# A change to a kernel

A Trainium2 kernel in Tile for eight cores. Each change is traced through the code before it is run; then its result is given, and at the end why.

## The inputs

From the reference program:

~~~python
D_MODEL = 4096
BATCH = 1
SEQ = 256
DEPTH = 1
MLA_HEADS = 16
Q_LORA_RANK = 1024
KV_LORA_RANK = 512
QK_NOPE_DIM = 128
QK_ROPE_DIM = 64
QK_HEAD_DIM = QK_NOPE_DIM + QK_ROPE_DIM
V_HEAD_DIM = 128
MLA_WIDTH = MLA_HEADS * V_HEAD_DIM
ROPE_THETA = 10000.0
Q_BLOCK = 128
DIL_GROUPS = ((128, 1), (512, 4), (2048, 16))
N_DIL_GROUPS = 3
DSWA_HEADS_PER_GROUP = 8
DSWA_HEADS = N_DIL_GROUPS * DSWA_HEADS_PER_GROUP
DSWA_HEAD_DIM = 128
DSWA_QKV_WIDTH = DSWA_HEADS * DSWA_HEAD_DIM
DSWA_WIDTH = DSWA_HEADS_PER_GROUP * DSWA_HEAD_DIM
REL_BUCKETS = 32
REL_MAX_DISTANCE = 1024
DEEPNORM_ALPHA = (2.0 * DEPTH) ** 0.25
DEEPNORM_BETA = (8.0 * DEPTH) ** -0.25
LN_EPS = 1e-5
RMS_EPS = 1e-6
NEG_INF = -1e30
IN_SPLITS = (
    Q_LORA_RANK,
    KV_LORA_RANK + QK_ROPE_DIM,
    DSWA_QKV_WIDTH,
    DSWA_QKV_WIDTH,
    DSWA_QKV_WIDTH,
    MLA_WIDTH,
    DSWA_WIDTH,
    D_MODEL,
    D_MODEL,
)
IN_WIDTH = sum(IN_SPLITS)
DSWA_V_START = IN_OFFSETS[3]
~~~

The reference program's inputs, by name, type and shape, before any split over the cores:

~~~text
x: bfloat16 [1, 256, 4096]
emb_ln_g: bfloat16 [4096]
emb_ln_b: bfloat16 [4096]
rel_bias: bfloat16 [32, 24]
w_in: bfloat16 [1, 4096, 22080]
q_a_norm_g: bfloat16 [1, 1024]
w_q_b: bfloat16 [1, 1024, 3072]
kv_a_norm_g: bfloat16 [1, 512]
w_kv_b: bfloat16 [1, 512, 4096]
w_o_mla: bfloat16 [1, 2048, 4096]
w_o_dswa: bfloat16 [1, 1024, 4096]
w_out: bfloat16 [1, 4096, 4096]
ln_g: bfloat16 [1, 4096]
ln_b: bfloat16 [1, 4096]
~~~

## The kernel

This version passes the check below.

~~~python
import math
import numpy as np
import ml_dtypes
from concourse import mybir, bass
BF = mybir.dt.bfloat16
F32 = mybir.dt.float32
ACT = mybir.ActivationFunctionType
ALU = mybir.AluOpType
AX = mybir.AxisListType
EN = mybir.EngineType
CORES = ("core_a", "core_b", "hbm")
GROUP = [list(range(8))]
ALPHA = 2.0 ** 0.25
S, D = 256, 4096
O_KV, O_DQ, O_DK, O_DV = 1024, 1600, 4672, 7744
O_GM, O_GD, O_RM, O_RD = 10816, 12864, 13888, 17984
def input_shard_spec():
    return {
        "x": (None, None, CORES),
        "emb_ln_g": (CORES,),
        "emb_ln_b": (CORES,),
        "w_q_b": (None, None, CORES),
        "w_kv_b": (None, None, CORES),
        "w_o_mla": (None, None, CORES),
        "w_o_dswa": (None, None, CORES),
        "w_out": (None, None, CORES),
        "rel_bias": (None, CORES),
        "ln_g": (None, CORES),
        "ln_b": (None, CORES),
    }
def _bias_select():
    rel = np.arange(-255, 256)
    n = np.abs(rel)
    nf = np.maximum(n, 1).astype(np.float32)
    large = 8 + (np.log(nf / np.float32(8)) / np.float32(math.log(1024 / 8)) * np.float32(8)).astype(np.int32)
    large = np.minimum(large, 15)
    bucket = np.where(rel > 0, 16, 0) + np.where(n < 8, n, large)
    m = np.zeros((35, 511), np.float32)
    m[bucket, np.arange(511)] = 1.0
    for g, (w, dil) in enumerate(((128, 1), (512, 4), (2048, 16))):
        half = w // (2 * dil)
        ok = (n % dil == 0) & (n // dil <= half)
        m[32 + g] = ~ok
    return m.astype(ml_dtypes.bfloat16)
def _group_select():
    m = np.zeros((3, 24), np.float32)
    for h in range(24):
        m[h // 8, h] = -1e30
    return m.astype(ml_dtypes.bfloat16)
def _rope_table():
    pos = np.arange(S, dtype=np.float32)
    inv = (1.0 / (np.float32(10000.0) ** (np.arange(0, 64, 2, dtype=np.float32) / np.float32(64)))).astype(np.float32)
    ang = (pos[:, None] * inv[None, :]).astype(np.float32)
    c, s = np.cos(ang).T, np.sin(ang).T
    cos = np.concatenate([c, c, c, c], 0)
    sin = np.concatenate([s, -s, s, -s], 0)
    return np.stack([cos, sin], 1).astype(np.float32)
def kernel(tc, ins, outs):
    nc = tc.nc
    pid = nc.partition_id()
    v, sc, te, gp, sy = nc.vector, nc.scalar, nc.tensor, nc.gpsimd, nc.sync
    out = outs[0][0]
    x = ins["x"][0]
    win = ins["w_in"][0]
    c_sel = nc.inline_tensor(_bias_select(), "bias_select")
    c_grp = nc.inline_tensor(_group_select(), "group_select")
    c_rope = nc.inline_tensor(_rope_table(), "rope_table")
    eye = np.eye(128, dtype=np.float32)
    c_id = nc.inline_tensor(np.concatenate([eye, eye[::-1]], 1).astype(ml_dtypes.bfloat16), "ident_flip")
    toe = nc.dram_tensor("toeplitz", [3, 511], BF)
    with tc.sbuf_pool(name="lay", bufs=1) as lay, \
            tc.sbuf_pool(name="one", bufs=1) as one, \
            tc.sbuf_pool(name="wp", bufs=7) as wp, \
            tc.sbuf_pool(name="tmp", bufs=2) as tmp, \
            tc.psum_pool(name="acc", bufs=4) as accp, \
            tc.psum_pool(name="att", bufs=2) as attp, \
            tc.psum_pool(name="tp", bufs=2) as tpp, \
            tc.manual_schedule(engines={EN.PE, EN.SP, EN.Activation, EN.DVE}):
        def T(shape, dt, name):
            return one.tile(shape, dt, name=name)
        def L(shape, dt, name, offset):
            return lay.tile(shape, dt, name=name, offset=offset)
        streams = iter(range(99))
        def gather(dst, src):
            with tc.collective(replica_groups=GROUP, shared_outs=[dst], sems=1, stream="s%d" % next(streams)) as cc:
                (r,) = cc.sems
                inc = cc.remote_dma_broadcast_einops(dst, src, remote_sem=r, repeat="R p f -> S p R f")
                cc.wait_inc(r, inc, acquire=[dst])
        def after(inst, other):
            tc.add_manual_dep(inst.ins, other.ins.name,
                              mybir.DependencyInfo(mybir.DependencyClass.Sync, mybir.DependencyReason.DATA),
                              reason="bandwidth")
        xo = L([128, 2, 512], BF, "xo", 66336)
        rows = T([8, 128], BF, "rows")
        rows2 = T([12, 128], BF, "rows2")
        ident_flip = T([128, 256], BF, "ident_flip")
        ident, flip = ident_flip[:, 0:128], ident_flip[:, 128:256]
        sy.dma_start(out=xo[:, 0, :], in_=x[0:128, :])
        sy.dma_start(out=xo[:, 1, :], in_=x[128:256, :])
        sc.dma_start(out=ident_flip[:], in_=c_id[:, :])
        sc.dma_start(out=rows[0:4, :], in_=ins["emb_ln_g"][:].rearrange("(a b) -> a b", b=128))
        sc.dma_start(out=rows[4:8, :], in_=ins["emb_ln_b"][:].rearrange("(a b) -> a b", b=128))
        wqk = L([128, 4, 1600], BF, "wqk", 0)
        def load_wqk(k, n, cols):
            return sy.dma_start(out=wqk[:, k:k + n, cols], in_=win[bass.ds(pid * 512 + k * 128, n * 128), cols]
                                .rearrange("(k p) n -> p k n", p=128))
        load_wqk(0, 1, slice(0, 768))
        load_wqk(1, 1, slice(0, 768))
        def load_w(src, off, width, ks, kc, gates=(), later=None):
            res = []
            for i, k in enumerate(range(0, ks, kc)):
                t = wp.tile([128, kc, width], BF, name="w", tag="w")
                cols = src[k * 128:(k + kc) * 128, :] if off is None else src[k * 128:(k + kc) * 128, bass.ds(off, width)]
                d = sy.dma_start(out=t[:], in_=cols.rearrange("(k p) n -> p k n", p=128))
                for at, g in gates:
                    if at == i:
                        after(d, g)
                if later and later[0] == i:
                    later[1].append(d)
                res.append(t)
            return lambda k: res[k // kc][:, k % kc, :]
        warm = T([128, 512], BF, "warm")
        v.memset(warm[:], 0.0)
        wact = T([128, 1], F32, "wact")
        sc.activation(wact[:], warm[:, 0:1], ACT.Exp)
        def warm_up(widths):
            a = accp.tile([128, 512], F32, name="a", tag="acc")
            for width in widths:
                te.matmul(a[:, 0:width], warm[:, 0:128], warm[:, 0:width], start=True, stop=True)
        warm_up([512] * 7 + [256])
        stp = T([128, 2, 6], F32, "stp")
        for t in range(2):
            bn = v.bn_stats(stp[:, t, :], xo[:, t, :])
        stev = T([128, 8, 2, 6], F32, "stev")
        gather(stev[:].rearrange("p r t f -> p r (t f)"), stp[:].rearrange("p t f -> p (t f)"))
        after(load_wqk(2, 2, slice(0, 768)), bn)
        load_wqk(0, 2, slice(768, 1600))
        load_wqk(2, 2, slice(768, 1600))
        nhalf = T([128, 2], F32, "nhalf")
        gp.memset(nhalf[:], -0.5)
        onesf = T([128, 128], F32, "onesf")
        gp.memset(onesf[:], 1.0)
        onesb = T([128, 1], BF, "onesb")
        gp.memset(onesb[:], 1.0)
        rs = L([128, 8, 442], F32, "rs", 12800)
        gp.memset(rs[:, :, 384:416], 0.0)
        gwb = T([128, 13, 2], F32, "gwb")
        gp.memset(gwb[:, 12, :], 0.0)
        gcol = T([128, 21], F32, "gcol")
        gp.memset(gcol[:, 20:21], 1.0)
        own = T([128, 2, S], BF, "own")
        gp.memset(own[:], 0.0)
        for t in range(2):
            gp.tensor_copy(own[:, t, t * 128:(t + 1) * 128], ident)
        identf = T([128, 128], F32, "identf")
        gp.tensor_copy(identf[:], ident)
        prow = tpp.tile([128, 8], BF, name="prow", tag="tp")
        te.transpose(prow[:], rows[:], ident[0:8, 0:8])
        v.tensor_copy(gcol[:, 0:8], prow[:])
        xg = L([128, 2, 4, 258], BF, "xg", 62208)
        pxs = []
        v.tensor_copy(xg[:, 0, :, 256], gcol[:, 0:4])
        v.tensor_copy(xg[:, 0, :, 257], gcol[:, 4:8])
        gp.memset(xg[:, 1, :, 256:258], 0.0)
        for i in range(2):
            px = tpp.tile([128, 2, S], BF, name="px", tag="tp")
            for k in range(2):
                for t in range(2):
                    te.transpose(px[:, k, t * 128:(t + 1) * 128], xo[:, t, (2 * i + k) * 128:(2 * i + k + 1) * 128], ident)
            for k in range(2):
                sc.activation(xg[:, 0, 2 * i + k, 0:256], px[:, k, :], ACT.Copy, scale=gcol[:, 2 * i + k:2 * i + k + 1])
            pxs.append(px)
        def xg_low(i):
            for k in range(2):
                g = v.scalar_tensor_tensor(xg[:, 1, 2 * i + k, 0:256], pxs[i][:, k, :], gcol[:, 2 * i + k:2 * i + k + 1],
                                           xg[:, 0, 2 * i + k, 0:256], op0=ALU.mult, op1=ALU.subtract)
            return g
        xg_ready = xg_low(0)
        def bias_rows():
            pv = tpp.tile([3, 511], F32, name="pv", tag="tp")
            te.matmul(pv[:], hsel[:], sel[:], start=True, stop=True)
            vb = T([3, 511], BF, "vb")
            sc.copy(vb[:], pv[:])
            sc.dma_start(out=toe[:, :], in_=vb[:])
            prow = tpp.tile([128, 12], BF, name="prow", tag="tp")
            te.transpose(prow[:], rows2[:], ident[0:12, 0:12])
            v.tensor_copy(gcol[:, 8:20], prow[:])
        dq_t = []
        def load_dq(i):
            dq_t.append(wp.tile([128, 8, 384], BF, name="w", tag="w"))
            return sy.dma_start(out=dq_t[-1][:], in_=win[i * 1024:(i + 1) * 1024, bass.ds(pid * 384 + O_DQ, 384)]
                                .rearrange("(k p) n -> p k n", p=128))
        def w_dq(k):
            return dq_t[k // 8][:, k % 8, :]
        after(load_dq(0), xg_ready)
        sel = T([35, 511], BF, "sel")
        sy.dma_start(out=sel[:], in_=c_sel[:, :])
        hsel = T([35, 3], BF, "hsel")
        sy.dma_start(out=hsel[0:32, :], in_=ins["rel_bias"][:, :])
        sy.dma_start(out=hsel[32:35, :], in_=c_grp[:, bass.ds(pid * 3, 3)])
        ropo = T([64, 2, 32], F32, "ropo")
        sy.dma_start(out=ropo[:], in_=c_rope[0:64, :, bass.ds(pid * 32, 32)])
        sy.dma_start(out=rows2[0:8, :], in_=ins["q_a_norm_g"][0].rearrange("(a b) -> a b", b=128))
        sy.dma_start(out=rows2[8:12, :], in_=ins["kv_a_norm_g"][0].rearrange("(a b) -> a b", b=128))
        def qa_tiles(ms, borrowed=0, hook=None):
            accs = {m: (attp.tile([128, 258], F32, name="a2", tag="s") if i < borrowed else
                        accp.tile([128, 258], F32, name="a", tag="acc")) for i, m in enumerate(ms)}
            for k in range(4):
                if k == 3 and hook:
                    hook()
                for hl in range(2):
                    for m in ms:
                        mw = 128 if m < 12 else 64
                        te.matmul(accs[m][0:mw, :], wqk[:, k, m * 128:m * 128 + mw], xg[:, hl, k, :],
                                  start=k == 0 and hl == 0, stop=k == 3 and hl == 1)
            return accs
        def qa_evict(accs):
            for m, a in accs.items():
                mw = 128 if m < 12 else 64
                src = a[0:mw, 0:256].rearrange("p (s t) -> p s t", s=8)
                if m % 2 == 0:
                    d = v.tensor_copy(rs[0:mw, :, m * 32:(m + 1) * 32], src)
                    v.tensor_copy(gwb[0:mw, m, :], a[0:mw, 256:258])
                else:
                    sc.copy(rs[0:mw, :, m * 32:(m + 1) * 32], src)
                    sc.copy(gwb[0:mw, m, :], a[0:mw, 256:258])
            return d
        mv = T([128, 2, 2], F32, "mv")
        stc = T([128, 2, 8, 6], F32, "stc")
        rstd = T([128, 2], F32, "rstd")
        nmr = T([128, 2], F32, "nmr")
        hown = T([128, 2, 512], F32, "hown")
        hto = L([128, 4, S], BF, "hto", 70432)
        v.tensor_copy(stc[:], stev[:].rearrange("p r t f -> p t r f"))
        for t in range(2):
            v.bn_aggr(mv[:, t, :], stc[:, t, :, :])
        v.tensor_scalar(rstd[:], mv[:, :, 1], 1e-5, None, op0=ALU.add)
        gp.tensor_tensor(rstd[:], rstd[:], nhalf[:], op=ALU.pow)
        xg_low(1)
        v.scalar_tensor_tensor(nmr[:], mv[:, :, 0], -1.0, rstd[:], op0=ALU.mult, op1=ALU.mult)
        sc.activation(hown[:, 0, :], xo[:, 0, :], ACT.Identity, bias=nmr[:, 0:1], scale=rstd[:, 0:1])
        v.tensor_scalar(hown[:, 1, :], xo[:, 1, :], mv[:, 1, 0:1], rstd[:, 1:2], op0=ALU.subtract, op1=ALU.mult)
        def h_transposed():
            for t in (1, 0):
                ph = tpp.tile([128, 4, 128], F32, name="ph", tag="tp")
                for k in range(4):
                    te.transpose(ph[:, k, :], hown[:, t, k * 128:(k + 1) * 128], identf[:])
                for k in range(4):
                    dst = hto[:, k, t * 128:(t + 1) * 128]
                    if t == 1:
                        sc.activation(dst, ph[:, k, :], ACT.Identity, bias=gcol[:, 4 + k:5 + k], scale=gcol[:, k:k + 1])
                    else:
                        evicted.append(v.tensor_scalar(dst, ph[:, k, :], gcol[:, k:k + 1], gcol[:, 4 + k:5 + k],
                                                       op0=ALU.mult, op1=ALU.add))
        evicted = []
        first = qa_tiles(range(6), borrowed=2, hook=h_transposed)
        hT = L([128, 32, S], BF, "hT", 29056)
        gather(hT[:].rearrange("p (r k) f -> p r (k f)", k=4), hto[:].rearrange("p k f -> p (k f)"))
        after(load_dq(1), evicted[-1])
        load_dq(2)
        load_dq(3)
        qa_evict({m: first[m] for m in (2, 3, 4, 5, 0, 1)})
        qa_evict(qa_tiles(range(6, 8)))
        bias_rows()
        dgs = T([128, 2, 2, 32], F32, "dgs")
        for t in range(2):
            for i, col in enumerate((mv[:, t, 0:1], rstd[:, t:t + 1])):
                v.tensor_scalar(dgs[:, t, i, :], own[:, t, bass.ds(pid * 32, 32)], col, None, op0=ALU.mult)
        qa_evict(qa_tiles(range(8, 10)))
        pmr = tpp.tile([128, 2, 32], F32, name="pmr", tag="tp")
        for t in range(2):
            te.matmul(pmr[:], onesf[:], dgs[:, t, :, :], start=t == 0, stop=t == 1)
        qa_evict(qa_tiles(range(10, 12)))
        qa_evict(qa_tiles([12]))
        whole = v.tensor_copy(rs[:, :, 416:442], gwb[:].rearrange("p m c -> p (m c)").unsqueeze(1).to_broadcast([128, 8, 26]))
        rcv = L([128, 8, 442], F32, "rcv", 72480)
        with tc.collective(replica_groups=GROUP, shared_outs=[rcv[:]], sems=1, stream="parts") as cc:
            (r,) = cc.sems
            inc = cc.remote_dma_broadcast_einops(rcv[:], rs[:], remote_sem=r, rearrange="R p S f -> S p R f")
            cc.wait_inc(r, inc, acquire=[rcv[:]])
        w_dk = load_w(win, pid * 384 + O_DK, 384, 32, 8, gates=((0, whole),))
        mr = T([128, 2, 32], F32, "mr")
        v.tensor_copy(mr[:], pmr[:])
        bias = T([128, 3, 2, S], BF, "bias")
        tap = toe[:, :]
        for t in range(2):
            src = bass.AP(tap.tensor, 128 - 128 * t, [[1, 128], [511, 3], [1, S]])
            sy.dma_start(out=bias[:, :, t, :], in_=src)
        late = []
        w_dv = load_w(win, pid * 384 + O_DV, 384, 32, 8, later=(3, late))
        wqb = T([128, 8, 384], BF, "wqb")
        sy.dma_start(out=wqb[:], in_=ins["w_q_b"][0].rearrange("(k p) n -> p k n", p=128))
        rope = T([128, 2, S], F32, "rope")
        sy.dma_start(out=rope[:], in_=c_rope[:, :, :])
        wkvb = T([128, 4, 512], BF, "wkvb")
        sy.dma_start(out=wkvb[:], in_=ins["w_kv_b"][0].rearrange("(k p) n -> p k n", p=128))
        w_gm = load_w(win, pid * 256 + O_GM, 256, 32, 16)
        w_gd = load_w(win, pid * 128 + O_GD, 128, 32, 32)
        w_r = [[load_w(win, pid * 512 + (off + 256 * c), 256, 32, 16) for off in (O_RM, O_RD)] for c in range(2)]
        gbo = T([128, 2, 512], BF, "gbo")
        lngb = T([128, 2, 512], BF, "lngb")
        for i, (one_gb, last_gb) in enumerate((("emb_ln_g", "ln_g"), ("emb_ln_b", "ln_b"))):
            sy.dma_start(out=gbo[:, i, :], in_=ins[one_gb][:].partition_broadcast(128))
            sy.dma_start(out=lngb[:, i, :], in_=ins[last_gb][0].partition_broadcast(128))
        wom = L([128, 16, 512], BF, "wom", 0)
        sy.dma_start(out=wom[:], in_=ins["w_o_mla"][0].rearrange("(k p) n -> p k n", p=128))
        def proj(w, cols, hooks={}):
            accs = [accp.tile([128, S], F32, name="a", tag="acc") for _ in cols]
            for c in range(4):
                for c0, a in zip(cols, accs):
                    for k in range(c * 8, c * 8 + 8):
                        te.matmul(a[:], w(k)[:, c0:c0 + 128], hT[:, k, :], start=k == 0, stop=k == 31)
                if c in hooks:
                    hooks[c]()
            return accs
        dqT = T([128, 3, S], BF, "dqT")
        dkT = T([128, 3, S], BF, "dkT")
        dvt = T([128, 2, 384], BF, "dvt")
        def tok(ap, n):
            return ap.unsqueeze(1).to_broadcast([128, n, 32])
        def feat(ap, n):
            return ap.unsqueeze(2).to_broadcast([128, n, 32])
        for j, a in enumerate(proj(w_dq, (0, 128, 256))):
            sc.activation(dqT[:, j, :], a[:], ACT.Copy, scale=128.0 ** -0.5)
        v.tensor_tensor(rcv[:, 0:4, :], rcv[:, 0:4, :], rcv[:, 4:8, :], op=ALU.add)
        v.tensor_tensor(rcv[:, 0:2, :], rcv[:, 0:2, :], rcv[:, 2:4, :], op=ALU.add)
        qk = T([128, 442], F32, "qk")
        v.tensor_tensor(qk[:], rcv[:, 0, :], rcv[:, 1, :], op=ALU.add)
        qk3 = qk[:, 0:416].rearrange("p (m t) -> p m t", t=32)
        gwr = qk[:, 416:442].rearrange("p (m c) -> p m c", c=2)
        u = T([128, 13, 32], F32, "u")
        v.tensor_tensor(u[:], tok(mr[:, 0, :], 13), feat(gwr[:, :, 0], 13), op=ALU.mult)
        v.tensor_tensor(u[:], qk3, u[:], op=ALU.subtract)
        v.tensor_tensor(u[:], u[:], tok(mr[:, 1, :], 13), op=ALU.mult)
        v.tensor_tensor(u[:], u[:], feat(gwr[:, :, 1], 13), op=ALU.add)
        sq = T([128, 12, 32], BF, "sq")
        sc.activation(sq[:], u[:, 0:12, :], ACT.Square)
        kt = T([64, 2, 32], F32, "kt")
        kpo = u[0:64, 12, :]
        v.tensor_tensor(kt[:, 0, :], kpo, ropo[0:64, 0, :], op=ALU.mult)
        v.tensor_tensor(kt[0:32, 1, :], u[32:64, 12, :], ropo[32:64, 1, :], op=ALU.mult)
        v.tensor_tensor(kt[32:64, 1, :], u[0:32, 12, :], ropo[0:32, 1, :], op=ALU.mult)
        v.tensor_tensor(u[0:64, 12, :], kt[:, 0, :], kt[:, 1, :], op=ALU.add)
        kph = T([64, 32], BF, "kph")
        v.tensor_copy(kph[:], u[0:64, 12, :])
        v.tensor_tensor(u[64:128, 12, :], u[0:64, 12, :], kph[:], op=ALU.subtract)
        v.tensor_tensor(u[:, 0:12, :], u[:, 0:12, :], feat(gcol[:, 8:20], 12), op=ALU.mult)
        rr = T([32, 2], F32, "rr")
        dr = T([32, 2, 32], F32, "dr")
        def sums():
            pss = tpp.tile([32, 2], F32, name="pss", tag="tp")
            for m in range(12):
                i = 0 if m < 8 else 1
                te.matmul(pss[:, i:i + 1], sq[:, m, :], onesb[:], start=m in (0, 8), stop=m in (7, 11))
            v.tensor_scalar(rr[:, 0:1], pss[:, 0:1], 1.0 / 1024, 1e-6, op0=ALU.mult, op1=ALU.add)
            v.tensor_scalar(rr[:, 1:2], pss[:, 1:2], 1.0 / 512, 1e-6, op0=ALU.mult, op1=ALU.add)
            gp.tensor_tensor(rr[:], rr[:], nhalf[0:32, :], op=ALU.pow)
            for i in range(2):
                v.tensor_scalar(dr[:, i, :], ident[0:32, 0:32], rr[:, i:i + 1], None, op0=ALU.mult)
        apk = T([128, 2, 13, 32], BF, "apk")
        aev = L([128, 8, 2, 13, 32], BF, "aev", 45824)
        def normed():
            pr = tpp.tile([128, 2, 32], F32, name="pr", tag="tp")
            te.matmul(pr[:], onesf[0:32, :], dr[:], start=True, stop=True)
            v.tensor_tensor(u[:, 0:8, :], u[:, 0:8, :], tok(pr[:, 0, :], 8), op=ALU.mult)
            v.tensor_tensor(u[:, 8:12, :], u[:, 8:12, :], tok(pr[:, 1, :], 4), op=ALU.mult)
            v.tensor_copy(apk[:, 0, :, :], u[:])
            after(late[0], v.tensor_tensor(apk[:, 1, :, :], u[:], apk[:, 0, :, :], op=ALU.subtract))
            gather(aev[:].rearrange("p r h m t -> p r (h m t)"), apk[:].rearrange("p h m t -> p (h m t)"))
        for j, a in enumerate(proj(w_dk, (0, 128, 256), {1: sums, 2: normed})):
            sc.copy(dkT[:, j, :], a[:])
        opf = T([128, 3, 2, 66], F32, "opf")
        opk = opf[:].bitcast(BF)
        mds, ps, pts = {}, {}, {}
        def dil_s(j):
            s = attp.tile([128, 2, S], F32, name="s", tag="s")
            for t in range(2):
                te.matmul(s[:, t, :], dqT[:, j, t * 128:(t + 1) * 128], dkT[:, j, :], start=True, stop=False)
                te.matmul(s[:, t, :], flip, bias[:, j, t, :], start=False, stop=True)
            md = tmp.tile([128, 2, 2], F32, name="md", bufs=3)
            nm = tmp.tile([128, 2], F32, name="nm")
            v.reduce_max(md[:, :, 0], s[:], axis=AX.X)
            v.tensor_scalar(nm[:], md[:, :, 0], -1.0, None, op0=ALU.mult)
            p = tmp.tile([128, 2, S], BF, name="p")
            for t in range(2):
                sc.activation(p[:, t, :], s[:, t, :], ACT.Exp, bias=nm[:, t:t + 1], accum_out=md[:, t, 1:2])
            mds[j], ps[j] = md, p
        def transposed(j, scale=False):
            p = ps[j]
            pT = tpp.tile([128, 2, S], BF, name="pT", tag="tp")
            for t in range(2):
                for kt in range(2):
                    te.transpose(pT[:, kt, t * 128:(t + 1) * 128], p[:, t, kt * 128:(kt + 1) * 128], ident)
            pTs = tmp.tile([128, 2, S], BF, name="pTs", bufs=3)
            v.tensor_copy(pTs[:], pT[:])
            pts[j] = pTs
        def dil_o(j):
            rd = tmp.tile([128, 2], F32, name="rd")
            v.reciprocal(rd[:], mds[j][:, :, 1])
            o = (attp.tile([128, 2, 128], F32, name="o", tag="s") if j < 2 else
                 tpp.tile([128, 2, 128], F32, name="o2", tag="tp"))
            for t in range(2):
                for kt in range(2):
                    te.matmul(o[:, t, :], pts[j][:, kt, t * 128:(t + 1) * 128], dvt[:, kt, j * 128:(j + 1) * 128],
                              start=kt == 0, stop=kt == 1)
            for t in range(2):
                v.tensor_scalar(opk[:, j, t, 0:128], o[:, t, :], rd[:, t:t + 1], None, op0=ALU.mult)
            v.tensor_copy(opf[:, j, :, 64:66], mds[j][:])
        dil_s(0)
        dil_s(1)
        accs = [accp.tile([128, 384], F32, name="a", tag="acc") for _ in range(2)]
        for c in range(4):
            for t in range(2):
                for k in range(c * 8, c * 8 + 8):
                    te.matmul(accs[t][:], hT[:, k, t * 128:(t + 1) * 128], w_dv(k), start=k == 0, stop=k == 31)
            if c == 0:
                transposed(0)
                transposed(1)
                dil_s(2)
            if c == 2:
                transposed(2)
                wpe = L([128, 8, 2, 64], BF, "wpe", 70432)
                sc.copy(wpe[:], wqb[:].rearrange("p k (h n) -> p k h n", h=2)[:, :, :, 128:192])
        for t in range(2):
            sc.copy(dvt[:, t, :], accs[t][:])
        def split(hi, lo, src):
            sc.copy(hi, src)
            v.tensor_tensor(lo, src, hi, op=ALU.subtract)
        qn = L([128, 2, 2, S], BF, "qn", 62208)
        kn = L([128, 2, 2, S], BF, "kn", 64256)
        qpe = T([128, 2, 2, S], BF, "qpe")
        vm = T([128, 2, 2, 128], BF, "vm")
        ta = L([128, 2, S], F32, "ta", 66336)
        def q_pe():
            a = accp.tile([128, S], F32, name="a", tag="acc")
            for k in range(8):
                for hl in range(2):
                    te.matmul(a[:], wpe[:, k, :, :].rearrange("p h n -> p (h n)"), aev[:, :, hl, k, :],
                              start=k == 0 and hl == 0, stop=k == 7 and hl == 1)
            return a
        def q_rope(a):
            v.tensor_tensor(ta[:, 0, :], a[:], rope[:, 0, :], op=ALU.mult)
            for b in range(4):
                o0, i0 = 32 * b, 32 * (b ^ 1)
                v.tensor_tensor(ta[o0:o0 + 32, 1, :], a[i0:i0 + 32, :], rope[i0:i0 + 32, 1, :], op=ALU.mult)
            v.tensor_tensor(ta[:, 0, :], ta[:, 0, :], ta[:, 1, :], op=ALU.add)
            for h in range(2):
                hp = slice(64 * h, 64 * h + 64)
                for half in range(2):
                    sc.copy(qpe[64 * half:64 * half + 64, h, 0, :], ta[hp, 0, :])
                for half in range(2):
                    v.tensor_tensor(qpe[64 * half:64 * half + 64, h, 1, :], ta[hp, 0, :], qpe[hp, h, 0, :], op=ALU.subtract)
        def q_nope(h):
            a = accp.tile([128, S], F32, name="a", tag="acc")
            for k in range(8):
                for hl in range(2):
                    te.matmul(a[:], wqb[:, k, h * 192:h * 192 + 128], aev[:, :, hl, k, :],
                              start=k == 0 and hl == 0, stop=k == 7 and hl == 1)
            split(qn[:, h, 0, :], qn[:, h, 1, :], a[:])
        def k_nope(h):
            a = accp.tile([128, S], F32, name="a", tag="acc")
            for k in range(4):
                for hl in range(2):
                    te.matmul(a[:], wkvb[:, k, h * 256:h * 256 + 128], aev[:, :, hl, 8 + k, :],
                              start=k == 0 and hl == 0, stop=k == 3 and hl == 1)
            split(kn[:, h, 0, :], kn[:, h, 1, :], a[:])
        sgm = T([128, 3, S], F32, "sgm")
        def gate(j, a):
            th = tmp.tile([128, S], F32, name="th", tag="f1", bufs=3)
            sc.activation(th[:], a[:], ACT.Tanh, scale=0.5)
            v.scalar_tensor_tensor(sgm[:, j, :], th[:], 1.0, a[:], op0=ALU.add, op1=ALU.mult)
        a = q_pe()
        for j in range(3):
            dil_o(j)
        q_rope(a)
        oev = L([128, 8, 3, 2, 66], F32, "oev", 16384)
        gather(oev[:].rearrange("p r a t f -> p r (a t f)"), opf[:].rearrange("p a t f -> p (a t f)"))
        ckh = L([128, 4, S], BF, "ckh", 68384)
        for k in range(4):
            sc.copy(ckh[:, k, :].rearrange("p (r t) -> p r t", t=32), aev[:, :, 0, 8 + k, :])
        for j, a in enumerate(proj(w_gm, (0, 128))):
            gate(j, a)
        q_nope(0)
        k_nope(0)
        q_nope(1)
        def mla_s(h):
            s = attp.tile([128, 2, S], F32, name="s", tag="s")
            for t in range(2):
                ts_ = slice(t * 128, (t + 1) * 128)
                for i, (ql, kl) in enumerate(((0, 0), (0, 1), (1, 0))):
                    te.matmul(s[:, t, :], qn[:, h, ql, ts_], kn[:, h, kl, :], start=i == 0, stop=False)
                for ql in range(2):
                    te.matmul(s[:, t, :], qpe[:, h, ql, ts_], aev[:, :, 0, 12, :], start=False, stop=ql == 1)
            mx = tmp.tile([128, 2], F32, name="mx")
            v.reduce_max(mx[:], s[:], axis=AX.X)
            nm = tmp.tile([128, 2], F32, name="nm")
            v.tensor_scalar(nm[:], mx[:], -(192.0 ** -0.5), None, op0=ALU.mult)
            den = tmp.tile([128, 2], F32, name="den")
            p = tmp.tile([128, 2, S], BF, name="p")
            for t in range(2):
                sc.activation(p[:, t, :], s[:, t, :], ACT.Exp, bias=nm[:, t:t + 1], scale=192.0 ** -0.5,
                              accum_out=den[:, t:t + 1])
            rd = tmp.tile([128, 2], F32, name="rd")
            v.reciprocal(rd[:], den[:])
            for t in range(2):
                v.tensor_scalar(p[:, t, :], p[:, t, :], rd[:, t:t + 1], None, op0=ALU.mult)
            ps["m", h] = p
        gam = T([128, 2, S], BF, "gam")
        def mla_o(h):
            o = attp.tile([128, S], F32, name="o", tag="s")
            for kt in range(2):
                te.matmul(o[:], vm[:, kt, h, :], pts["m", h][:, kt, :], start=kt == 0, stop=kt == 1)
            v.scalar_tensor_tensor(gam[:, h, :], sgm[:, h, :], 0.5, o[:], op0=ALU.mult, op1=ALU.mult)
        k_nope(1)
        wv = wkvb[:].rearrange("p k (h n) -> p k h n", h=2)[:, :, :, 128:256]
        for t in range(2):
            a = accp.tile([128, 2, 128], F32, name="a", tag="acc")
            for k in range(4):
                te.matmul(a[:], ckh[:, k, t * 128:(t + 1) * 128], wv[:, k, :, :], start=k == 0, stop=k == 3)
            sc.copy(vm[:, t, :, :], a[:])
        mla_s(0)
        mla_s(1)
        gev = L([128, 8, 2, S], BF, "gev", 72480)
        def mla_out():
            mla_o(0)
            mla_o(1)
            gather(gev[:].rearrange("p r a f -> p r (a f)"), gam[:].rearrange("p a f -> p (a f)"))
        minef = T([128, 3, 2, 66], F32, "minef")
        mine = minef[:].bitcast(BF)
        bmb = T([128, 2, 128], BF, "bmb")
        def mixture():
            oflat = oev[:].rearrange("p r a t f -> p (r a t f)")
            for g in range(3):
                v.tensor_copy(minef[:, g, :, :].rearrange("p t f -> p (t f)"), oflat[:, bass.ds(pid * 132 + g * 1056, 132)])
            mden = minef[:, :, :, 64:66]
            M = T([128, 2], F32, "M")
            v.tensor_tensor(M[:], mden[:, 0, :, 0], mden[:, 1, :, 0], op=ALU.max)
            v.tensor_tensor(M[:], M[:], mden[:, 2, :, 0], op=ALU.max)
            eg = T([128, 3, 2], F32, "eg")
            for g in range(3):
                v.tensor_tensor(eg[:, g, :], mden[:, g, :, 0], M[:], op=ALU.subtract)
            sc.activation(eg[:], eg[:], ACT.Exp)
            v.tensor_tensor(eg[:], eg[:], mden[:, :, :, 1], op=ALU.mult)
            es = T([128, 2], F32, "es")
            v.reduce_sum(es[:], eg[:].rearrange("p g t -> p t g"), axis=AX.X)
            v.reciprocal(es[:], es[:])
            for g in range(3):
                v.tensor_tensor(eg[:, g, :], eg[:, g, :], es[:], op=ALU.mult)
            bm = T([128, 2, 128], F32, "bm")
            for t in range(2):
                v.tensor_scalar(bm[:, t, :], mine[:, 0, t, 0:128], eg[:, 0, t:t + 1], None, op0=ALU.mult)
                v.scalar_tensor_tensor(bm[:, t, :], mine[:, 1, t, 0:128], eg[:, 1, t:t + 1], bm[:, t, :],
                                       op0=ALU.mult, op1=ALU.add)
                v.scalar_tensor_tensor(bmb[:, t, :], mine[:, 2, t, 0:128], eg[:, 2, t:t + 1], bm[:, t, :],
                                       op0=ALU.mult, op1=ALU.add)
        gate(2, proj(w_gd, (0,), {2: lambda: transposed(("m", 0))})[0])
        wod = L([128, 8, 512], BF, "wod", 16384)
        sy.dma_start(out=wod[:], in_=ins["w_o_dswa"][0].rearrange("(k p) n -> p k n", p=128))
        wo_r = ins["w_out"][0].rearrange("(r c p) n -> c p r n", c=4, p=128)
        w_out = []
        for c in range(4):
            t = wp.tile([128, 8, 512], BF, name="w", tag="w")
            sy.dma_start(out=t[:], in_=wo_r[c])
            w_out.append(t)
        rT = L([128, 8, S], BF, "rT", 84768)
        def merge_gate(i, cc, hooks={}):
            for j, a in enumerate(proj(w_r[cc][i], (0, 128), hooks)):
                sc.activation(rT[:, 4 * i + 2 * cc + j, :], a[:], ACT.Tanh, scale=0.5)
        mev = [L([128, 8, S], BF, "mev%d" % c, 45824 + 4096 * c) for c in range(4)]
        def y(c):
            am = accp.tile([128, S], F32, name="a", tag="acc")
            for k in range(16):
                te.matmul(am[:], wom[:, k, c * 128:(c + 1) * 128], gev[:, k // 2, k % 2, :], start=k == 0, stop=k == 15)
            ad = accp.tile([128, S], F32, name="a", tag="acc")
            for k in range(8):
                te.matmul(ad[:], wod[:, k, c * 128:(c + 1) * 128], dev[:, k, :], start=k == 0, stop=k == 7)
            m1 = tmp.tile([128, S], F32, name="m1", tag="f1", bufs=3)
            m2 = tmp.tile([128, S], F32, name="m2", tag="f1", bufs=3)
            mg = tmp.tile([128, S], BF, name="mg")
            v.scalar_tensor_tensor(m1[:], rT[:, c, :], 1.0, am[:], op0=ALU.add, op1=ALU.mult)
            v.scalar_tensor_tensor(m2[:], rT[:, 4 + c, :], 1.0, ad[:], op0=ALU.add, op1=ALU.mult)
            v.tensor_tensor(mg[:], m1[:], m2[:], op=ALU.add)
            gather(mev[c][:], mg[:])
        gad = T([128, S], BF, "gad")
        dev = L([128, 8, S], BF, "dev", 80672)
        def mixed():
            pb = tpp.tile([128, S], BF, name="pb", tag="tp")
            for t in range(2):
                te.transpose(pb[:, t * 128:(t + 1) * 128], bmb[:, t, :], ident)
            v.scalar_tensor_tensor(gad[:], sgm[:, 2, :], 0.5, pb[:], op0=ALU.mult, op1=ALU.mult)
            gather(dev[:], gad[:])
        merge_gate(0, 0, {0: lambda: transposed(("m", 1)), 1: mla_out, 2: mixture})
        merge_gate(1, 0, {1: mixed})
        merge_gate(0, 1)
        merge_gate(1, 1)
        for t in range(2):
            v.tensor_tensor(hown[:, t, :], hown[:, t, :], gbo[:, 0, :], op=ALU.mult)
            v.tensor_tensor(hown[:, t, :], hown[:, t, :], gbo[:, 1, :], op=ALU.add)
            v.tensor_scalar(hown[:, t, :], hown[:, t, :], ALPHA, None, op0=ALU.mult)
        for c in range(4):
            y(c)
        def w_out_mm(a, t, c, cols):
            for rr in range(8):
                te.matmul(a[:], mev[c][:, rr, t * 128:(t + 1) * 128], w_out[c][:, rr, cols],
                          start=c == 0 and rr == 0, stop=c == 3 and rr == 7)
        stores = []
        def finish(t, accs, halves):
            z = L([128, 512], F32, "z%d" % t, 2048 * t)
            sz = tmp.tile([128, 2, 6], F32, name="sz")
            for i, cs in enumerate(halves):
                v.scalar_tensor_tensor(z[:, cs], accs[i], 0.5, hown[:, t, cs], op0=ALU.mult, op1=ALU.add)
                bn = v.bn_stats(sz[:, i, :], z[:, cs])
            szev = tmp.tile([128, 8, 2, 6], F32, name="szev")
            gather(szev[:].rearrange("p r i f -> p r (i f)"), sz[:].rearrange("p i f -> p (i f)"))
            mz = tmp.tile([128, 2], F32, name="mz")
            v.bn_aggr(mz[:], szev[:].rearrange("p r i f -> p (r i) f"))
            rz = tmp.tile([128, 1], F32, name="rz")
            v.tensor_scalar(rz[:], mz[:, 1:2], 1e-5, None, op0=ALU.add)
            gp.tensor_tensor(rz[:], rz[:], nhalf[:, 0:1], op=ALU.pow)
            zn = L([128, 2, 256], BF, "zn%d" % t, 4096 + 1024 * t)
            for cs in halves:
                v.scalar_tensor_tensor(z[:, cs], z[:, cs], mz[:, 0:1], lngb[:, 0, cs], op0=ALU.subtract, op1=ALU.mult)
            for i, cs in enumerate([slice(0, 256), slice(256, 512)]):
                v.scalar_tensor_tensor(zn[:, i, :], z[:, cs], rz[:], lngb[:, 1, cs], op0=ALU.mult, op1=ALU.add)
                zev = L([128, 8, 256], BF, "zev%d%d" % (t, i), 29056 + 4096 * (2 * t + i))
                gather(zev[:], zn[:, i, :])
                stores.append((sy, sc)[i].dma_start(
                    out=out[t * 128:(t + 1) * 128, :].rearrange("p (r h f) -> h p r f", h=2, f=256)[i], in_=zev[:]))
            return bn
        a0 = accp.tile([128, 512], F32, name="a", tag="acc")
        for c in range(4):
            w_out_mm(a0, 0, c, slice(0, 512))
        halves = [slice(0, 256), slice(256, 512)]
        finish(0, [a0[:, cs] for cs in halves], halves)
        halves = [slice(0, 384), slice(384, 512)]
        a1 = []
        for cs in halves:
            a1.append(accp.tile([128, cs.stop - cs.start], F32, name="a", tag="acc"))
            for c in range(4):
                w_out_mm(a1[-1], 1, c, cs)
        after(stores[1], finish(1, [a[:] for a in a1], halves))
~~~

## The check

Each version is built for the chip and then run in the instruction-level simulator with its race detector on. The run must end, and the outputs must be finite and agree with the reference within bounds. A version can fail by a data race, a semaphore race, a deadlock, NaN or inf, wrong values, a read of memory that it has not written, or a refusal by the build. The simulator fills memory that was never written with NaN and refuses most reads of bytes that still belong to an earlier tile. Tile gives a tile its slot at its first write; tiles of one tag take their slots in the order in which the code first writes them, while other ready work may be reordered; a deadlock over slots is found when the kernel is built. The race detector takes semaphore waits and drains, with what follows from them, as order. Queue order serves between TensorE's matmuls and transposes, except in the row-tile case below; on another engine it does not order a compute instruction's write after an earlier compute instruction's read, whatever the distance. It also counts as data races, when nothing orders them, two engines on one PSUM bank and 32-partition quadrant, reads included; two matmuls from different row tiles of one tiling mode into one bank and quadrant; and two Pool instructions in which different Q7 cores both read or both write the same 16 partitions, the cores being counted from each operand's start partition. A wait on an engine's compute instruction covers its earlier compute instructions. Most reads of SBUF or PSUM bytes last written under another tensor's name are refused, padding included.

## Change 1, to the kernel above

~~~diff
--- before.py
+++ after.py
@@ -2,6 +2,7 @@
 import numpy as np
 import ml_dtypes
 from concourse import mybir, bass
+from concourse.libnrt import PhysicalAddress, get_dma_mask_from_physical, logical_to_physical_core_id
 BF = mybir.dt.bfloat16
 F32 = mybir.dt.float32
 ACT = mybir.ActivationFunctionType
@@ -620,12 +621,34 @@
             zn = L([128, 2, 256], BF, "zn%d" % t, 4096 + 1024 * t)
             for cs in halves:
                 v.scalar_tensor_tensor(z[:, cs], z[:, cs], mz[:, 0:1], lngb[:, 0, cs], op0=ALU.subtract, op1=ALU.mult)
-            for i, cs in enumerate([slice(0, 256), slice(256, 512)]):
-                v.scalar_tensor_tensor(zn[:, i, :], z[:, cs], rz[:], lngb[:, 1, cs], op0=ALU.mult, op1=ALU.add)
-                zev = L([128, 8, 256], BF, "zev%d%d" % (t, i), 29056 + 4096 * (2 * t + i))
-                gather(zev[:], zn[:, i, :])
-                stores.append((sy, sc)[i].dma_start(
-                    out=out[t * 128:(t + 1) * 128, :].rearrange("p (r h f) -> h p r f", h=2, f=256)[i], in_=zev[:]))
+            zev = L([128, 2, 8, 256], BF, "zev%d" % t, 29056 + 8192 * t)
+            cols = [slice(0, 256), slice(256, 512)]
+            dsts = [out[t * 128:(t + 1) * 128, :].rearrange("p (r h f) -> h p r f", h=2, f=256)[i] for i in range(2)]
+            def scaled(i):
+                v.scalar_tensor_tensor(zn[:, i, :], z[:, cols[i]], rz[:], lngb[:, 1, cols[i]], op0=ALU.mult, op1=ALU.add)
+            if t == 0:
+                for i in range(2):
+                    scaled(i)
+                    gather(zev[:, i, :, :], zn[:, i, :])
+                    stores.append((sy, sc)[i].dma_start(out=dsts[i], in_=zev[:, i, :, :]))
+                return bn
+            for i in range(2):
+                scaled(i)
+            with tc.collective(replica_groups=GROUP, shared_outs=[zev[:]], sems=2, stream="last") as cc:
+                for arm in tc.SwitchCoreId([EN.Pool]):
+                    rank = arm.logical % 8
+                    chip = [logical_to_physical_core_id(arm.logical - rank + q, arm.node_id_4) for q in range(8)]
+                    to = PhysicalAddress.from_phys(chip[0], node_id=arm.node_id_4)
+                    mask = get_dma_mask_from_physical(chip[rank], chip[0])
+                    for i in range(2):
+                        cc.remote_dma(zev[:, i, rank, :], zn[:, i, :], remote_sem=cc.sems[i], pid=to.pnc,
+                                      routing_id=to.rid, dma_engine_mask=mask)
+                    if rank == 0:
+                        got = sum(bin(get_dma_mask_from_physical(q, chip[0])).count("1") for q in chip)
+                        for i in range(2):
+                            cc.wait_inc(cc.sems[i], got, acquire=[zev[:, i, :, :]])
+                for i in range(2):
+                    (sy, sc)[i].dma_start(out=dsts[i], in_=zev[:, i, :, :])
             return bn
         a0 = accp.tile([128, 512], F32, name="a", tag="acc")
         for c in range(4):
~~~

### Trace

1. The hunks in order.
- Import: adds `PhysicalAddress`, `get_dma_mask_from_physical` and `logical_to_physical_core_id`.
- Tile hunk: the `zev%d%d` tiles `[128, 8, 256]` become one `zev%d` `[128, 2, 8, 256]` per `t`, at `29056 + 8192 * t`. `cols`, `dsts` and `scaled(i)` rename the old expressions.
- `t == 0` arm: the old scheme, with `zev[:, i, :, :]` as gather target and store source.
- `t == 1` arm: both `scaled(i)` run first. Then one collective with `sems=2` contains a `SwitchCoreId` on Pool, a `remote_dma` per half toward `chip[0]`, a wait on rank 0 only, and two stores outside the switch. `stores` gets no entry for `t == 1`.

2. Placement. A half is 8 × 256 × 2 = 4096 bytes, so a tile is 8192. `zev0` covers 29056 to 37248 and `zev1` covers 37248 to 45440. Before, the four tiles stood at 29056, 33152, 37248 and 41344, each of 4096 bytes, so the span is unchanged. The only earlier owner of that span is `hT`, at 29056 with 32 × 256 × 2 = 16384 bytes, ending at 45440. `oev` is 8 × 3 × 2 × 66 × 4 = 12672 bytes from 16384, ending at exactly 29056. `aev` and the `mev` tiles start at 45824. There is no growth, and `zev1` sits exactly on the second half of `hT`, slices k = 16 to 31.

3. The `t == 0` arm. For i = 0, `scaled(0)` writes `zn[:, 0, :]`, the gather fills `zev[:, 0, 0..7, :]` on every core, and `sy` stores `zev[:, 0, :, :]`. For i = 1 the same happens in the other half with `sc`. Could the second gather overwrite what the first store still reads? The halves are bytes 0 to 4095 and 4096 to 8191 of the tile, which are disjoint. The gather broadcasts from all eight ranks, so each core's eight slots are all written under the name `zev0`, and `cc.wait_inc(r, inc, acquire=[dst])` precedes the store. This arm closes.

4. Indices of `stores`. After `finish(0, ...)` the list has two entries. `after(stores[1], finish(1, ...))` uses index 1, the `sc` store of `t == 0`, as before. Dropping the later appends loses no consumer. `finish(1, ...)` still returns `bn`, now through the final `return bn`. Closed.

5. Source operands for `t == 1`. `zn1` is at 5120 to 6144 and `z1` at 2048 to 4096, which do not overlap. `scaled(0)` and `scaled(1)` read `z`, `rz` and `lngb`, and write 256 bf16 columns each. Both are VectorE SBUF operations with the same operand forms as before. Each `remote_dma` moves `zn[:, i, :]`, shape `[128, 256]`, into `zev[:, i, rank, :]`, also `[128, 256]`. The shapes agree.

6. The sends by rank.
- Rank 0: `chip[rank]` is `chip[0]`, so it sends its columns to itself, into slot 0 of both halves.
- Rank 3: `to` is still built from `chip[0]`; slot 3 on core 0 is written.
- Rank 7: slot 7 on core 0 is written.

Thus core 0 receives slots 0 to 7 of both halves, 16 pieces in all. Each rank's mask is `get_dma_mask_from_physical(chip[rank], chip[0])`, and `got` adds the bit counts of the same eight masks. If each engine in a mask posts one increment, the sum matches. The Trainium skill says that each participating engine posts a +1 after its data; whether `remote_dma` counts this way at the receiver is left to the builder, which is not printed. Each half has its own semaphore, `cc.sems[0]` or `cc.sems[1]`, so increments from the two halves cannot fill each other's wait. The count shows no disagreement in the printed lines.

7. Core 0's stores. `cc.wait_inc(cc.sems[i], got, acquire=[zev[:, i, :, :]])` is inside `if rank == 0:`, and so exists in that arm. It acquires exactly the bytes that `dma_start(out=dsts[i], in_=zev[:, i, :, :])` reads, with `zev` declared in `shared_outs`. On core 0 all eight slots are written before the store under the printed intent. How Pool's wait in one arm orders the SP and Activation queues outside the switch is the builder's work and is not printed.

8. The other cores' stores. Is there any writer of `zev1` on core 1? The candidate writers are the `remote_dma` calls, and every one has `pid=to.pnc` and `routing_id=to.rid` with `to = PhysicalAddress.from_phys(chip[0], ...)`. None targets `chip[1]` to `chip[7]`. No memset, copy or local DMA writes `zev` in the `t == 1` branch. In the old code, `gather(zev[:], zn[:, i, :])` broadcast to every core, so this writer is gone on seven cores.

Does the store also go away there? The lines `for i in range(2): (sy, sc)[i].dma_start(out=dsts[i], in_=zev[:, i, :, :])` are at the indentation of `for arm in ...`, outside the switch and outside `if rank == 0:`. The `SwitchCoreId` list has only `EN.Pool`, while the stores are on SP and Activation. So the stores execute on all eight cores.

9. What core 1 reads. Its bytes 37248 to 45440 were last written by the `hT` gather, as slices k = 16 to 31. The store reads them under `zev1`. The check refuses most reads of bytes last written under another tensor's name, this store's read included, so the first such store on any of cores 1 to 7 is refused. Could `shared_outs=[zev[:]]` count as a write? It declares the target of remote writes; it puts no data there, and no data ever arrives on those cores.

Even if the read were let through, `out[128:256, :]` on those cores would hold bf16 values of `hT`, not the normalised rows. Only a check that ignored both the outputs and the memory reads of those seven cores would miss it.

10. Remaining places. Without a wait on ranks 1 to 7, their semaphores also receive no increment, so nothing hangs there. Their sends read `zn1`, which no later instruction overwrites. Core 0's target bytes, formerly `hT`, were last read by the `merge_gate` and `proj` matmuls; `shared_outs` is a visible cover against an early remote write, and the handshake behind it is not printed. The physical-address helpers are likewise not printed, so no fault is claimed from them.

11. Weighing. The address helpers, the count `got` and the switch are uncertain but show no contradiction. The store on ranks 1 to 7 has no writer for its source on any schedule, and its bytes belong to `hT`. That makes it the first certain failure, ahead of the wrong values it would otherwise store. The forecast is a refused read of another tile's data. The remaining doubt is that only core 0 may be held to account.

Verdict before the run: it reads memory that it has not written, or goes out of bounds (chance of passing: 17 in 100).

### Result

The version read memory that it had not written, or went out of bounds.

~~~text
concourse.bass_interp.WorkerFailure: Worker process crashed during simulation: 2 (exit code 1), 3 (exit code 1), 4 (exit code 1), 5 (exit code 1), 6 (exit code 1), 7 (exit code 1), 8 (exit code 1)
Worker 2 raised RuntimeError: Attempt to read data for sbuf tensor zev1_1836 (id: 165) accessed memory that's potentially conflicting with
- hT_301 (line 83, id: 34)
(The other workers' errors are in this exception's `raised`, and on stderr.)
~~~

## Trying a fix

Step 9 found this fault. Workers 2 to 8 are the seven cores other than core 0; worker 2's read of `zev1` meets `hT`, whose slices 16 to 31 fill 37248 to 45440. A repair must confine both stores to rank 0, on branches that SP and Activation also take.

~~~diff
--- before.py
+++ after.py
@@ -636,5 +636,5 @@
                 scaled(i)
             with tc.collective(replica_groups=GROUP, shared_outs=[zev[:]], sems=2, stream="last") as cc:
-                for arm in tc.SwitchCoreId([EN.Pool]):
+                for arm in tc.SwitchCoreId([EN.Pool, EN.SP, EN.Activation]):
                     rank = arm.logical % 8
                     chip = [logical_to_physical_core_id(arm.logical - rank + q, arm.node_id_4) for q in range(8)]
@@ -648,6 +648,6 @@
                         for i in range(2):
                             cc.wait_inc(cc.sems[i], got, acquire=[zev[:, i, :, :]])
-                for i in range(2):
-                    (sy, sc)[i].dma_start(out=dsts[i], in_=zev[:, i, :, :])
+                        for i in range(2):
+                            (sy, sc)[i].dma_start(out=dsts[i], in_=zev[:, i, :, :])
             return bn
         a0 = accp.tile([128, 512], F32, name="a", tag="acc")
~~~

Only rank 0 now reads `zev1`, and each store waits for its half's count announced in the same arm, so the refused read is gone. The other cores leave rows 128 to 255 of their own `out` unwritten, which fails if every core's output is compared. The count `got` and a switch over three engines have not yet been proved by a run. Core 0 raised nothing in the printed message, which weighs slightly in favour. Chance of passing: 62 in 100.

The patched version passed the check.

The run confirms that rank 0's arm can hold both stores and that the check accepts seven cores without `out[128:256, :]`; it was not run on a chip. The patch cures the fault: no core reads `zev1` unless the sends fill it. It keeps the sends to one core and gives up only the seven cores' stores, which had no data. The two hunks were tested only together. No other printed read of `zev1` needs mending. Confining the stores is not the only repair, as the "must" before the patch has it: sending the pieces to the seven cores as well would also give their stores a writer, but would take back the change.

## Why change 1 failed

The check refuses most reads of bytes last written under another tensor's name. Before the change, `gather(zev[:], zn[:, i, :])` broadcast each half to every core, so each store on each core had all eight slots written under its own tile's name. After it every send goes to core 0, while both stores of `zev1` still run on all eight cores.

That the patched version passes suggests that the seven cores' copies of rows 128 to 255 are not compared; the comparing code is not printed.

On a chip (not run) the seven cores would store stale `hT` values as rows 128 to 255 of their output; whether anything uses those copies is not printed.

The trace in hindsight. The forecast was right, and steps 8 and 9 decided it.

Step 10 gives a false ground: "Without a wait on ranks 1 to 7 ... nothing hangs there". After the join a dependent waits for the largest count over the arms, and the join pads the others, so in the failing version the stores on ranks 1 to 7 wait too, for a count that the join itself supplies. That nothing hangs there is true for this reason, not for lack of a wait.

Step 7 left the ordering of the stores to the unprinted builder and spoke of "Pool's wait", which is false: `cc.wait_inc` as written here executes nothing on Pool, and makes this core's later reads and writes of the acquired bytes, here the two stores, wait for the count. Step 6 rested on the mask count without seeing the builder's; the patched version keeps those lines and passes, which settles this doubt for the check.

The doubt at the end of step 11, that only core 0 may be held to account, was fair for the outputs but not for the memory reads.

To carry over. When a broadcast is replaced by sends to one core, check on each other core who writes the landing tile before any read left outside the rank test. Where there is no writer, either give that core one or, if its result is not needed, move the read into the receiving rank's arm, on a switch that its engines also take.
